# A change to a kernel

A Trainium2 kernel in raw Bass. Each change is traced through the code before it is run; then its result is given, and at the end why.

## The inputs

From the reference program:

~~~python
D_MODEL = 1024
BATCH = 1
SEQ = 256
DEPTH = 2
GRID_W = 64
CTX_LEN = 256
HEAD_DIM = 64
ROPE_BASE = 10000.0
EPS = 1e-6
NEG_INF = -1e30
ATTN_SCALE = HEAD_DIM ** -0.5
Q_BLOCK = 128
CHUNK = 128
A_GROUPS = 4
A_GROUP_DIM = 128
A_WIDTH = A_GROUPS * A_GROUP_DIM
B_HEADS = 4
B_QK_WIDTH = 2 * B_HEADS * HEAD_DIM
B_V_DIM = 2 * HEAD_DIM
B_V_WIDTH = B_HEADS * B_V_DIM
KV_START = 2 * A_WIDTH + B_QK_WIDTH
EVEN_IN = 2 * A_WIDTH + 2 * B_QK_WIDTH + B_V_WIDTH
EVEN_OUT = A_WIDTH + B_V_WIDTH
C_HEADS = 16
C_KV_HEADS = 4
C_GROUP = C_HEADS // C_KV_HEADS
WINDOW = 128
C_Q_WIDTH = C_HEADS * HEAD_DIM
C_KV_WIDTH = C_KV_HEADS * HEAD_DIM
C_IN = C_Q_WIDTH + 2 * C_KV_WIDTH
FFN_HIDDEN = ((8 * D_MODEL + 3 * 256 - 1) // (3 * 256)) * 256
N_EVEN = (DEPTH + 1) // 2
N_ODD = DEPTH // 2
CHUNK_2 = 64
SWA_HEADS = 8
SWA_KV_HEADS = 2
SWA_GROUP = SWA_HEADS // SWA_KV_HEADS
SWA_WINDOW = 128
SWA_WIN_CHUNKS = (SWA_WINDOW + CHUNK_2 - 1) // CHUNK_2
RWKV_HEADS = 4
RWKV_W_RANK = 64
def setup_inputs(seed=0):
    out = dict(first_inputs(seed))
    for name, value in second_inputs(seed + 1).items():
        if name != "x":
            out[name + "_2"] = value
    return out
def setup_inputs(seed=0):
    import zlib
    import numpy as np
    out = dict(_drawn_inputs(seed))
    spreads = {}
    factors = {'norm1_g': 4.962,
     'norm2_g': 4.889,
     'sgu_b': 2.839,
     'diff_lq1': 8.0,
     'diff_lk1': 2.965,
     'diff_lq2': 2.913,
     'diff_subln_g': 6.918,
     'odd_sink': 8.0,
     'swa_sinks_2': 8.0,
     'rwkv_w_up_2': 4.546,
     'rwkv_a0_2': 8.0,
     'rwkv_k_k_2': 6.424,
     'rwkv_k_a_2': 4.824,
     'rwkv_gn_g_2': 5.117,
     'rwkv_gn_b_2': 8.0,
     'gate_bias_2': 4.828,
     'router_b_2': 5.618}
    for name, (base, spread) in spreads.items():
        noise = np.random.default_rng([zlib.crc32(name.encode()), seed]).standard_normal(out[name].shape)
        drawn = base * np.exp(spread * noise) if base else spread * noise
        out[name] = __import__('jax').numpy.asarray(drawn.astype(out[name].dtype))
    for name, factor in factors.items():
        out[name] = (out[name] * factor).astype(out[name].dtype)
    return out
~~~

## The kernel

This version passes the check below. Parts that the changes do not touch are left out, as marked.

~~~python
from contextlib import ExitStack
from itertools import product
import numpy as np
import concourse.bass as bass
from concourse import mybir
F32 = mybir.dt.float32
F32R = mybir.dt.float32r
U32 = mybir.dt.uint32
ALU = mybir.AluOpType
ACT = mybir.ActivationFunctionType
AX_X = mybir.AxisListType.X
P = 128
D = 1024
KD = D // P
T = 256
TC = 256
TT = T + TC
HD = 64
SCALE = HD ** -0.5
FH = 11
# ... lines 21 to 36 stand in the diff
AHEAD = 4
# ... lines 38 to 43 left out
ALPHA = 4.0 ** 0.25
# ... lines 45 to 62 left out
    at, out = 0, {}
# ... lines 64 to 81 left out
    half = j % 32 < 16
# ... lines 83 to 105 left out
    low = (r // 2 == c64 // 2) & (r > c64)
    high = (r // 2 == c64 // 2) & (r < c64)
# ... lines 108 to 157 left out
    assert sum(n for kind, n in order if kind == "gate") == len(PAIRS) * KD
    assert sum(n for kind, n in order if kind == "branch") == len(PAIRS)
    return order
def stream_plan():
    blocks, starts, projections = [], [], []
# ... lines 163 to 171 left out
        for kk in range(KD):
# ... lines 173 to 178 left out
        for kk in range(KD):
# ... lines 180 to 182 left out
        for kk in range(KD):
# ... lines 184 to 206 left out
    for half in range(2):
# ... lines 208 to 216 left out
    for half in range(2):
# ... lines 218 to 224 left out
        for kk in range(KD):
# ... lines 226 to 228 left out
        for kk in range(KD):
# ... lines 230 to 233 left out
        for kind, n in mixer_fill():
# ... lines 235 to 263 left out
def build(nc, stream, experts, params, consts, xin, final_rows, out):
    with ExitStack() as ctx:
        def sb(name, *shape, dt=F32):
            return ctx.enter_context(nc.sbuf_tensor(name, [P, *shape], dt))
        def sem(name):
            return ctx.enter_context(nc.semaphore(name))
# ... lines 270 to 277 left out
        with ExitStack() as late:
            late.enter_context(nc.sbuf_tensor("under_late", [P, (RING + 2 * SPLIT) * CHUNK * P + KD * TT + NPAR + CO["rot"][0]], F32))
            LAST = late.enter_context(nc.sbuf_tensor("LAST", [P, 2, D], F32))
            XEB = late.enter_context(nc.sbuf_tensor("XEB", [P, KD, P], F32))
            HB = late.enter_context(nc.sbuf_tensor("HB", [P, FH, H], F32))
        with ExitStack() as rounding:
            rounding.enter_context(nc.sbuf_tensor("under_rounded", [P, (RING + 2 * SPLIT) * CHUNK * P], F32))
            XR = rounding.enter_context(nc.sbuf_tensor("XR", [P, KD, TT], F32R))
        slots = sb("slots", RING + 2 * SPLIT, CHUNK * P)
        X = sb("X", KD, TT)
# ... lines 288 to 292 left out
        idx8 = sb("idx8", 2, 8, dt=U32)
        with ExitStack() as feed_forward:
            def ffb(name, *shape, dt=F32):
                return feed_forward.enter_context(nc.sbuf_tensor(name, [P, *shape], dt))
            AH, AL = ffb("AH", KD, TT, dt=F32R), ffb("AL", KD, TT, dt=F32R)
            HH, HL = ffb("HH", FH, TT, dt=F32R), ffb("HL", FH, TT, dt=F32R)
            SQ, RS = ffb("SQ", KD, TT), ffb("RS", TT)
            TMP = ffb("TMP", 2, TT)
        with ExitStack() as projecting:
            PH = projecting.enter_context(nc.sbuf_tensor("PH", [P, KD, TT], F32R))
            projecting.enter_context(nc.sbuf_tensor("gap0", [P, 4096], F32))
            CL = projecting.enter_context(nc.sbuf_tensor("CL", [P, KD, TT], F32R))
            CH1 = projecting.enter_context(nc.sbuf_tensor("CH1", [P, KD, T], F32R))
            PL = projecting.enter_context(nc.sbuf_tensor("PL", [P, KD, TT], F32R))
        with ExitStack() as routing:
            def rtb(name, *shape, dt=F32):
# ... lines 309 to 325 stand in the diff
            ZO = ending.enter_context(nc.sbuf_tensor("ZO", [P, 2, D], F32))
# ... lines 327 to 329 left out
        PHN, PLN, CLN = narrow(PH), narrow(PL), narrow(CL)
        EARLY_HI, EARLY_LO = (buffer[:, :, NARROW:NARROW + T + 2] for buffer in (AH, AL))
        SHIFT_COL, GAIN_COL = T, T + 1
        A = sb("A", KD, TT)
        S = sb("S", SCR)
        bank = [ctx.enter_context(nc.psum_tensor(f"bank{i}", [P, 512], F32)) for i in range(8)]
        NORM, ADA = bank[6], bank[7]
# ... lines 337 to 343 left out
        def pr(name, a=0, b=None):
            lo, hi = PO[name]
            return par[:, lo + a:(hi if b is None else lo + b)]
        def cn(name, a=0, b=None):
            lo, hi = CO[name]
# ... lines 349 to 368 left out
        ident, sel8 = cn("ident"), cn("sel8").rearrange("p (e c) -> p e c", e=8)
# ... lines 370 to 427 left out
        IDXF, CWT = small(130, 4), view(RT0, 2, 8)
# ... lines 429 to 437 stand in the diff
            return PLACE_MORE[:, t, rank:rank + 1] if side and rank < 3 else PLACE[:, t, rank:rank + 1]
        def weight_of(i, t):
            rank = TILES[i][1]
# ... lines 441 to 444 left out
            return bank[2 * half + side]
# ... lines 446 to 453 stand in the diff
            return bank[2 * (q % 2) + (1 - side if alone(k) else side)]
# ... lines 455 to 457 left out
        pair_loaded = [sem(f"pair_loaded{i}") for i in range(PAIR_SLOTS)]
        pair_hi, pair_taken, pair_begun = sem("pair_hi"), sem("pair_taken"), sem("pair_begun")
# ... lines 460 to 492 left out
        router_mm, route_tables, slot_mm, slot_kept = sem("router_mm"), sem("route_tables"), sem("slot_mm"), sem("slot_kept")
# ... lines 494 to 500 stand in the diff
        e_down, e_yh, e_yl, e_sum = sem("expert_down"), sem("expert_yh"), sem("expert_yl"), sem("expert_sum")
        place_kept, last_in, z_var, z_root, z_out = sem("place_kept"), sem("last_in"), sem("z_var"), sem("z_root"), sem("z_out")
# ... lines 503 to 569 left out
        def _(sp):
# ... lines 571 to 583 left out
            for n in range(RING, CHUNKS):
                if n == 4 * RING - 1:
                    sp.dma_start(par[:, FIRST_PAR:], params[:, FIRST_PAR:]).then_inc(tables_in, 16)
                    sp.dma_start(con[:, FIRST_CON:], consts[:, FIRST_CON:]).then_inc(tables_in, 16)
                slot_left(n - RING)
                sp.dma_start(ring[:, n % RING, :], stream[n]).then_inc(w_loaded[n % RING], 16)
            def half_left(p):
                k, r = divmod(p, TILE_PAIRS)
                i = next(i for i, _, kind in sides(k) if kind is HALF)
                if r in UNIT_AT:
                    sp.wait_ge(e_unit, unit_count(k, UNIT_AT[r], i))
                elif r == TILE_PAIRS - 1:
# ... lines 596 to 607 stand in the diff
                elif s < RING:
                    for at in (s, s + 1):
                        slot_left(CHUNKS - 1 - (CHUNKS - 1 - at) % RING)
                else:
# ... lines 612 to 625 stand in the diff
                    cols = slice(half * 512, (half + 1) * 512)
                    sp.dma_start(out[t, :, cols], ZO[:, t, cols]).then_inc(out_done, 16)
            sp.wait_ge(out_done, 16 * 4)
        @block.tensor
        def _(pe):
# ... lines 631 to 660 left out
            def split_tile(o, hi, lo, k, fresh=False, hidden=False):
                for kk in range(k):
# ... lines 663 to 668 left out
                    first = n % CHUNK == 0
# ... lines 670 to 951 left out
            def passes(p, at, w, o, hi, lo, start, stop, begins):
                s = split_pair(p) % PAIR_SPLIT
                ins = pe.matmul(o, hi, WHE[:, s, at:at + w], start=start, stop=False)
                if begins:
# ... lines 956 to 961 stand in the diff
                pe.matmul(bank[5][:, 0:P], ONES[:, :], BEFORE[:, :], start=True, stop=True).then_inc(slot_mm, 1)
                rw = pr("router_w").rearrange("p (k e) -> p k e", k=KD)
                for kk in range(KD):
# ... lines 965 to 1009 stand in the diff
                    for t in range(2):
                        ins = pe.matmul(b[:, c * count * P:(c + 1) * count * P], src[:, t, at:at + P],
# ... lines 1012 to 1028 stand in the diff
                for t in range(2):
                    ins = pe.matmul(b[:, T:T + 1], PICK[:, t, i % 2, :].bitcast(F32), weight_of(i, t), start=t == 0, stop=t == 1)
                ins.then_inc(e_spread, 1)
# ... lines 1032 to 1090 left out
            def pair_step(k, r, i, side, kind):
                p, q = TILE_PAIRS * k + r, min(r // 4, UNITS - 1)
                if r < 22:
                    per = 2 if q < UNITS - 1 else 4
# ... lines 1095 to 1118 stand in the diff
                            pe.wait_ge(e_hl, units_to(k, q - 2))
                    elif r >= 22:
                        for b in (2 * r - 44, 2 * r - 43):
                            if b == 0 and alone(k):
                                pe.wait_ge(e_hidden, units_to(k, UNITS - 2))
                            if b == 0 and not alone(k):
                                pe.wait_ge(e_hl, units_to(k, UNITS - 2))
# ... lines 1126 to 1132 stand in the diff
                        pe.wait_ge(pair_loaded[p % PAIR_SLOTS], 16 * (p // PAIR_SLOTS + 1))
                    for i, side, kind in sides(k):
                        if kind is FULL or alone(k):
                            pair_step(k, r, i, side, kind)
                            if side == 0 and not alone(k):
                                for n in gathers_at(k, r):
                                    gather(hosted, n)
# ... lines 1140 to 1149 stand in the diff
                    if r == last_turn(k):
                        hidden_turned(k, UNITS - 1)
# ... lines 1152 to 1156 left out
                    if r == 29 and k + 1 < len(ROUNDS):
                        for i, _, _ in sides(k + 1):
# ... lines 1159 to 1169 stand in the diff
                if early is None:
# ... lines 1171 to 1434 left out
        def _(act):
            st = dict(u=0, a=0, t=0, g=0, tmp=0, c=0, h=0, ada=0, p=0, pair=0, early=0)
            def f(o, i, fn, **kw):
                return nc.scalar.activation(o, i, fn, **kw)
# ... lines 1439 to 1648 left out
            def pairs_to(upto):
                while st["pair"] < upto:
                    s = st["pair"]
                    p = pair_of(s)
                    act.wait_ge(pair_loaded[p % PAIR_SLOTS], 16 * (p // PAIR_SLOTS + 1))
                    if s >= PAIR_SPLIT:
                        act.wait_ge(pair_begun, s - PAIR_SPLIT + 2)
                    f(WHE[:, s % PAIR_SPLIT, :], pair(p), ACT.Copy).then_inc(pair_hi, 1)
                    st["pair"] += 1
            def gathered(g, n):
                count = GATHERS[g][1]
                act.wait_ge(e_gathered, gathered_units(g) + n + 1)
                blocks = 4 // count
                at = blocks * (n % (2 * count))
                f((XEH if n < 2 * count else XEL)[:, at:at + blocks, 0:count, :],
                  gathered_bank(g, n)[:, :].rearrange("p (a b c) -> p a b c", a=blocks, b=count), ACT.Copy).then_inc(e_xe, 1)
# ... lines 1665 to 1671 left out
            def hidden_silu(k, q):
                for i, side, kind in sides(k):
                    w = P if kind is HALF else unit_width(q)
                    act.wait_ge(e_unit, unit_count(k, q, i))
                    f(hidden_slot(q, side)[:, 0:w], unit_bank(q, side)[:, 0:w], ACT.Silu).then_inc(e_silu, 1)
            def weighted_high(k, half):
                for i, side, kind in sides(k):
                    w = T if kind is HALF else 512
                    act.wait_ge(e_kept, i + 1)
# ... lines 1681 to 1686 stand in the diff
                    if r in UNIT_AT:
                        hidden_silu(k, UNIT_AT[r])
                    if r in turned_at(k):
                        hidden_high(k, turned_at(k)[r])
                    if r == last_turn(k):
                        hidden_high(k, UNITS - 1)
                    for n in gathers_at(k, r):
                        gathered(HOSTED[k], n)
                    if r == 27:
# ... lines 1696 to 1711 stand in the diff
                    f(ROOT[:, t:t + 1], MOMENTS[:, t, 1:2], ACT.Sqrt, bias=pr("eps5_scaled")).then_inc(z_root, 1)
            act.wait_ge(cond_in, 16)
            act.wait_ge(rows_clear, 1)
            f(cs[:, 6:6 + 8 * KD].rearrange("p (k i) -> p k i", i=8)[:, :, 0:2], pr("cvec").rearrange("p (k i) -> p k i", i=2),
              ACT.Silu).then_inc(silu_c, 1)
# ... lines 1717 to 1815 left out
        def _(dve):
            V = nc.vector
            st = dict(u=0, a=0, g=0, tmp=0, chain=0, c=0, h=0, p=0, pair=0)
            def link(ins):
                st["chain"] += 1
                ins.then_inc(dve_chain, 1)
                dve.wait_ge(dve_chain, st["chain"])
# ... lines 1823 to 2092 left out
            def low_to(upto):
                while st["c"] < min(upto, CHUNKS):
                    c, s = st["c"], split_index(st["c"])
                    dve.wait_ge(w_hi, s + 1)
                    V.tensor_tensor(WL[:, s % SPLIT, :], ring[:, c % RING, :], WH[:, s % SPLIT, :].bitcast(F32),
                                    ALU.subtract).then_inc(w_taken, 1)
                    st["c"] += 1
            def hidden_low(q, tt):
                dve.wait_ge(h_hi, st["h"] + q + 1)
                hh, hl = (HH, HL) if tt == TT else (HHN, HLN)
# ... lines 2103 to 2109 stand in the diff
                V.tensor_copy(LGT[0:8, :], bank[6][0:8, 0:T]).then_inc(router_kept, 1)
# ... lines 2111 to 2133 left out
            def rank():
# ... lines 2135 to 2138 left out
                V.tensor_copy(IDXS[:, :], idx8[:, 0, :]).then_inc(ranked, 1)
# ... lines 2140 to 2146 left out
                ins.then_inc(ranks_ready, 1)
# ... lines 2148 to 2154 stand in the diff
                    dve.wait_ge(e_spread, i - 1)
                for t in range(2):
                    if TILES[i][3] is FULL:
                        ins = V.tensor_scalar(PICK[:, t, i % 2, :], SLOT[:, :], place(i, t), None, ALU.is_equal)
                    else:
                        for g in range(2):
                            ins = V.tensor_scalar(PICK[:, t, i % 2, g * H:(g + 1) * H], SLOT[:, 0:H], place(i, t), None,
                                                  ALU.is_equal)
                ins.then_inc(e_pick, 1)
            def pairs_to(upto):
                while st["pair"] < upto:
                    s = st["pair"]
                    dve.wait_ge(pair_hi, s + 1)
                    V.tensor_tensor(WLE[:, s % PAIR_SPLIT, :], pair(pair_of(s)), WHE[:, s % PAIR_SPLIT, :].bitcast(F32),
                                    ALU.subtract).then_inc(pair_taken, 1)
                    st["pair"] += 1
            def weights():
                dve.wait_ge(top_e, 1)
                link(V.tensor_scalar(EE[:, 2:4], EE[:, 0:2], 1.0, None, ALU.add))
                link(V.reciprocal(EE[:, 4:6], EE[:, 2:4]))
                link(V.tensor_tensor(EE[:, 6:8], EE[:, 4:6], EE[:, 0:2], ALU.mult))
                for t in range(2):
                    V.tensor_scalar(OH[:, 0, :], IDXS[:, :], IDXF[:, 2 * t:2 * t + 1], EE[:, 4 + t:5 + t],
                                    ALU.is_equal, ALU.mult)
# ... lines 2179 to 2193 stand in the diff
                V.scalar_tensor_tensor(PLACE[:, 0, :], KEPT[:, 0:8], 1.0, MASK[:, 0, :], ALU.add, ALU.mult)
# ... lines 2195 to 2208 stand in the diff
                if TILES[i][3] is FULL:
                    V.tensor_copy(CE[:, i % 4, :], b[:, 0:T])
                else:
                    for g in range(2):
                        V.tensor_scalar(CE[:, half_slot(i, g), :], b[:, 0:T], cn("blk64")[:, g * H:g * H + 1], None, ALU.mult)
                V.tensor_scalar(WEIGHT[:, i % 4:i % 4 + 1], b[:, T:T + 1], 1.0 / ALPHA, None, ALU.mult).then_inc(e_kept, 1)
# ... lines 2215 to 2233 left out
            def weighted_low(k, half):
                for i, side, kind in sides(k):
                    w = T if kind is HALF else 512
                    cols = slice(half * w, (half + 1) * w)
                    dve.wait_ge(e_yh, down_count(k, half, i))
# ... lines 2239 to 2273 stand in the diff
                            token_stats(0, t)
                weighted_low(k, 1)
            def token_stats(half, t):
                dve.wait_ge(e_sum, 2 * half + t + 1)
                return V.bn_stats(STATS[:, 2 * t + half, :], bank[4 + 2 * half + t][:, :])
# ... lines 2279 to 2285 stand in the diff
                dve.wait_ge(last_in, 16)
# ... lines 2287 to 2752 left out
FIRST_EXPERT = FFN_START[6]
# ... lines 2754 to 2759 left out
def read_count(c):
    return sum(min(c + 1, hi) - lo + (c >= hi) for lo, hi in WHOLE if lo <= c)
# ... lines 2762 to 2767 stand in the diff
    return TURNED_AT if alone(k) else TURNED_SOONER
def tiles_of(k):
# ... lines 2770 to 2775 stand in the diff
    return [(i, side, kind) for i, (n, _, side, kind) in enumerate(TILES) if n == k]
# ... lines 2777 to 2787 left out
def gathers_at(k, r):
    if k not in HOSTED:
        return ()
    units = 4 * GATHERS[HOSTED[k]][1]
    if alone(k):
        return (r - 24,) if 24 <= r < 24 + units else ()
    return (2 * (r - 23), 2 * (r - 23) + 1) if 23 <= r < 27 else ()
def host_of(g):
    return next(k for k, hosted in HOSTED.items() if hosted == g)
# ... lines 2797 to 2803 stand in the diff
def pair_of(s):
    n, r = divmod(s, TILE_PAIRS)
# ... lines 2806 to 2810 left out
def split_limit(k, ahead):
    rounds = split_rounds()
    if k not in rounds:
        return TILE_PAIRS * sum(n < k for n in rounds)
    at = TILE_PAIRS * rounds.index(k)
    stretch = TILE_PAIRS if k + 1 not in rounds else ahead
    return at + min(ahead, stretch)
def half_slot(i, g):
    return i % 4 if g == 0 else 4 + i // 8
def gathered_units(g):
# ... lines 2821 to 2828 stand in the diff
def split_index(c):
    return c - sum(hi - lo for lo, hi in WHOLE if lo < c)
def kernel(**inputs):
# ... lines 2832 to 2852 left out
    def put(name, v):
        lo, hi = PO[name]
# ... lines 2855 to 2884 left out
        lo, hi = PO[f"fbias_{l}"]
# ... lines 2886 to 2890 left out
    experts = stream[FIRST_EXPERT:].reshape(-1, 2, P, CHUNK * P).transpose(0, 2, 1, 3).reshape(-1, P, 2 * CHUNK * P)
# ... lines 2892 to 2900 left out
~~~

## The check

Each version is built for the chip and then run in the instruction-level simulator with its race detector on. The run must end, and the outputs must be finite and agree with the reference within bounds. A version can fail by a data race, a semaphore race, a deadlock, NaN or inf, wrong values, a read of memory that it has not written, or a refusal by the build. The simulator fills memory that was never written with NaN and refuses most reads of bytes that still belong to an earlier tile.

## Change 1, to the kernel above

~~~diff
--- before.py
+++ after.py
@@ -21,16 +21,17 @@
 HID = 2 * FH * P
 EXPERTS = 8
 FULL, HALF = "full", "half"
-ROUNDS = ((0, (FULL, FULL)), (1, (FULL, FULL)), (2, (FULL, HALF)), (3, (FULL,)), (4, (FULL,)), (5, (FULL,)), (6, (FULL,)), (7, (HALF,)))
+ROUNDS = ((0, ()), (1, ()), (2, (FULL, HALF)), (3, (FULL,)), (4, (FULL,)), (5, (FULL,)), (6, (FULL,)), (7, (HALF,)))
 TILES = [(k, rank, 1 if kind is HALF else n, kind) for k, (rank, kinds) in enumerate(ROUNDS) for n, kind in enumerate(kinds)]
-HOSTED = {0: 1, 1: 2, 2: 3, 4: 4, 6: 5}
+HOSTED = {1: 0, 2: 1, 4: 2, 6: 3}
 H = P // 2
 UNITS = 6
 TILE_PAIRS = 33
 PAIR_SLOTS = 11
 PAIR_SPLIT = 4
 PAIRS_AHEAD = 3
-GATHERS = ((0, 2), (2, 2), (4, 2), (6, 2), (8, 2), (10, 1))
+GATHERS = ((0, 2), (2, 2), (4, 2), (6, 1))
+TOKEN_ROUNDS = 2
 CHUNK = 4
 RING = 11
 SPLIT = 6
@@ -309,17 +310,18 @@
                 return routing.enter_context(nc.sbuf_tensor(name, [P, *shape], dt))
             WHE, WLE = rtb("WHE", PAIR_SPLIT, 2 * CHUNK * P, dt=F32R), rtb("WLE", PAIR_SPLIT, 2 * CHUNK * P, dt=F32R)
             XTH, XTL = rtb("XTH", 2, D, dt=F32R), rtb("XTL", 2, D, dt=F32R)
+            rtb("apart", 32)
             XEH, XEL = rtb("XEH", KD, 2, P, dt=F32R), rtb("XEL", KD, 2, P, dt=F32R)
             HEH, HEL = rtb("HEH", 2, FH, P, dt=F32R), rtb("HEL", 2, FH, P, dt=F32R)
             HE, CE = rtb("HE", 4, 2 * P), rtb("CE", 6, T, dt=F32R)
-            rtb("under_router", 25728 - 24576)
+            rtb("under_router", 25728 - 24576 - 32)
             BEFORE, ONES, SLOT = rtb("BEFORE", P), rtb("ONES", P), rtb("SLOT", P)
             PICK = rtb("PICK", 2, 2, P, dt=F32R)
             MASK, PLACE = rtb("MASK", 2, EXPERTS), rtb("PLACE", 2, EXPERTS)
             PLACE_MORE = rtb("PLACE_MORE", 2, 3)
             RANKED, IDXS = rtb("RANKED", EXPERTS), rtb("IDXS", EXPERTS)
-            WEIGHT = rtb("WEIGHT", 4)
-            SAME, KEPT, COUNT = rtb("SAME", P, dt=F32R), rtb("KEPT", 32), rtb("COUNT", EXPERTS)
+            WEIGHT, SHARE = rtb("WEIGHT", 4), rtb("SHARE", 2, TOKEN_ROUNDS)
+            KEPT, COUNT = rtb("KEPT", 32), rtb("COUNT", EXPERTS)
             STATS, MOMENTS, ROOT = rtb("STATS", 4, 6), rtb("MOMENTS", 2, 2), rtb("ROOT", 2)
         with ExitStack() as ending:
             ending.enter_context(nc.sbuf_tensor("under_tokens", [P, 2 * KD * TT], F32))
@@ -429,9 +431,23 @@
         OH, LGT = view(RT0 + 320, 2, 8), view(RT0 + 384, T)
         def pair(p):
             return slots[:, pair_slot(p):pair_slot(p) + 2, :].rearrange("p a b -> p (a b)")
+        def token_bank(q, value, n):
+            count = unit_width(q) // P
+            return bank[4 * (1 - q % 2) + count * value + n][:, 0:T]
+        def token_down_bank(k, half, t):
+            return bank[2 - 2 * half + t if k == 0 or half == 0 else 4 + t]
+        def token_hidden(q, n):
+            return HE[:, 2 * (q % 2) + n, :]
+        def token_rows(x, kk):
+            return x[:, kk, :, :].rearrange("p a b -> p (a b)")
+        def token_sum(t, half):
+            at = 2 * (2 * half + t)
+            return X[:, at:at + 2, T:TT]
+        def by_halves(b):
+            return b[:, :].rearrange("p (a b) -> p a b", a=2)
         def gathered_bank(g, n):
-            if g == 0:
-                return bank[n % 2]
+            if over_tokens(host_of(g)):
+                return bank[6 + n % 2]
             return bank[(1, 3)[n % 2]] if alone(host_of(g)) else bank[2 + n % 2]
         def place(i, t):
             _, rank, side, _ = TILES[i]
@@ -446,8 +462,7 @@
         def hidden_slot(q, side):
             return HE[:, 2 * (q % 2) + side, :]
         def spread_bank(i):
-            j = i - first_tile(TILES[i][0])
-            return bank[j if i >= 2 else 2 + j]
+            return bank[i - first_tile(TILES[i][0])]
         def unit_width(q):
             return 2 * P if q < UNITS - 1 else P
         def turned_bank(k, q, side):
@@ -494,7 +509,11 @@
         mask_ready, count_mm, ranked, ranks_ready = sem("mask_ready"), sem("count_mm"), sem("ranked"), sem("ranks_ready")
         place_mm, mix_ready, e_xb = sem("place_mm"), sem("mix_ready"), sem("expert_xb")
         x_turned, xt_hi, xt_lo = sem("x_turned"), sem("xt_hi"), sem("xt_lo")
-        e_pick, e_gathered, e_xe, e_xl = (sem(f"expert_{n}") for n in ("pick", "gathered", "xe", "xl"))
+        e_pick, e_gathered, e_xe = (sem(f"expert_{n}") for n in ("pick", "gathered", "xe"))
+        t_xh, t_xl, t_down, t_kept = sem("token_xh"), sem("token_xl"), sem("token_down"), sem("token_kept")
+        t_begun = sem("token_sum_begun")
+        t_unit, t_silu, t_hidden = sem("token_unit"), sem("token_silu"), sem("token_hidden")
+        t_hh, t_hl = sem("token_hh"), sem("token_hl")
         e_spread, e_kept = sem("expert_spread"), sem("expert_kept")
         e_unit, e_silu, e_hidden = sem("expert_unit"), sem("expert_silu"), sem("expert_hidden")
         e_turned, e_hh, e_hl = sem("expert_turned"), sem("expert_hh"), sem("expert_hl")
@@ -596,12 +615,11 @@
                     sp.wait_ge(e_down, down_count(k, 1, i))
                 else:
                     sp.wait_ge(pair_read, half_read(p))
-            which = []
             for p in range(TILE_PAIRS * EXPERTS):
                 s = pair_slot(p)
                 if p >= PAIR_SLOTS:
                     left = p - PAIR_SLOTS
-                    if FULL in kinds_of(left):
+                    if left // TILE_PAIRS in split_rounds():
                         sp.wait_ge(pair_taken, split_pair(left) + 1)
                     if HALF in kinds_of(left):
                         half_left(left)
@@ -612,14 +630,15 @@
                     sp.wait_ge(n_mean, 3)
                 if p == 0:
                     sp.wait_ge(ranked, 1)
-                    which = [nc.values_load(idx8[0:1, 0, j:j + 1], engines=[mybir.EngineType.SP], min_val=0,
-                                            max_val=EXPERTS - 1,
-                                            skip_runtime_bounds_check_because="an index of one of the eight experts")
-                             for j in range(EXPERTS)]
                 k, r = divmod(p, TILE_PAIRS)
+                if r == 0:
+                    rank = ROUNDS[k][0]
+                    which = nc.values_load(idx8[0:1, 0, rank:rank + 1], engines=[mybir.EngineType.SP], min_val=0,
+                                           max_val=EXPERTS - 1,
+                                           skip_runtime_bounds_check_because="an index of one of the eight experts")
                 if k == 1 and r == 0:
                     sp.dma_start(LAST[:, :, :], final_rows).then_inc(last_in, 16)
-                sp.dma_start(pair(p), experts[bass.ds(which[ROUNDS[k][0]] * TILE_PAIRS + r, 1)]).then_inc(pair_loaded[p % PAIR_SLOTS], 16)
+                sp.dma_start(pair(p), experts[bass.ds(which * TILE_PAIRS + r, 1)]).then_inc(pair_loaded[p % PAIR_SLOTS], 16)
             for t in range(2):
                 for half in range(2):
                     sp.wait_ge(z_out, 2 * t + half + 1)
@@ -956,6 +975,11 @@
                     ins.then_inc(pair_begun, 1)
                 pe.matmul(o, lo, WHE[:, s, at:at + w], start=False, stop=False)
                 return pe.matmul(o, hi, WLE[:, s, at:at + w], start=False, stop=stop)
+            def turn_x(n):
+                t, dh = divmod(n, 2)
+                for c in range(4):
+                    ins = pe.transpose(bank[n][:, c * P:(c + 1) * P], X[:, 4 * dh + c, t * P:(t + 1) * P], ident)
+                ins.then_inc(x_turned, 1)
             def dispatch():
                 pe.wait_ge(gemm_free, st["u"])
                 pe.wait_ge(route_tables, 2)
@@ -965,45 +989,35 @@
                     pe.wait_ge(n_out, 2 * KD + kk + 1)
                     ins = pe.matmul(bank[6][0:EXPERTS, 0:T], rw[:, kk, :], X[:, kk, 0:T], start=kk == 0, stop=kk == KD - 1)
                 ins.then_inc(router_mm, 1)
-                def turn_x(t, dh):
-                    for c in range(4):
-                        ins = pe.transpose(bank[2 + 2 * t + dh][:, c * P:(c + 1) * P], X[:, 4 * dh + c, t * P:(t + 1) * P], ident)
-                    ins.then_inc(x_turned, 1)
-                turn_x(0, 0)
+                turn_x(0)
                 pe.wait_ge(router_kept, 1)
                 for t in range(2):
                     ins = pe.transpose(bank[7][:, 8 * t:8 * t + 8], LGT[0:8, t * P:(t + 1) * P], ident[0:8, 0:8])
                 ins.then_inc(router_turned, 1)
-                turn_x(0, 1)
-                turn_x(1, 0)
-                pe.wait_ge(slot_kept, 1)
-                turn_x(1, 1)
+                turn_x(1)
                 pe.wait_ge(mask_ready, 1)
                 for t in range(2):
                     ins = pe.matmul(bank[6][:, 0:EXPERTS], ONES[:, :], MASK[:, t, :], start=t == 0, stop=t == 1)
                 ins.then_inc(count_mm, 1)
+                turn_x(2)
                 pe.wait_ge(ranks_ready, 1)
                 pe.matmul(bank[6][:, 0:16], BEFORE[:, :], MASK[:, :, :].rearrange("p a b -> p (a b)"), start=True, stop=True)
                 pe.matmul(bank[6][:, 16:24], ONES[:, :], MASK[:, 0, :], start=True, stop=True).then_inc(place_mm, 1)
+                turn_x(3)
+                pe.wait_ge(slot_kept, 1)
+                pe.wait_ge(place_kept, 1)
             def gather(g, n):
                 first, count = GATHERS[g]
                 b, blocks = gathered_bank(g, n), 4 // count
                 if n == 0:
                     pe.wait_ge(e_pick, first + count)
-                if g == 0:
-                    if n == 0:
-                        pe.wait_ge(xt_hi, 4)
-                    if n == 4:
-                        pe.wait_ge(xt_lo, 4)
-                    if 2 <= n < 6:
-                        pe.wait_ge(e_xe, n - 1)
-                    elif n >= 6:
-                        pe.wait_ge(e_xl, n - 5)
+                if n < 2 and over_tokens(host_of(g)):
+                    pe.wait_ge(t_hl, UNITS * (host_of(g) + 1))
                 elif n < 2:
                     k = host_of(g)
                     pe.wait_ge(e_hl, units_to(k, UNITS - 2 if alone(k) and n == 0 else UNITS - 1))
                 else:
-                    pe.wait_ge(e_xe, moved_units(g) + n - 1)
+                    pe.wait_ge(e_xe, gathered_units(g) + n - 1)
                 src = XTH if n < 2 * count else XTL
                 for c in range(blocks):
                     at = (blocks * (n % (2 * count)) + c) * P
@@ -1012,17 +1026,16 @@
                                         PICK[:, t, 0:count, :].rearrange("p a b -> p (a b)"), start=t == 0, stop=t == 1)
                 ins.then_inc(e_gathered, 1)
             def own_sums():
+                pe.wait_ge(t_kept, 4 * TOKEN_ROUNDS)
                 for half, t in product(range(2), range(2)):
-                    for src in (XTH, XTL):
-                        pe.matmul(bank[4 + 2 * half + t][:, :], SAME[:, :], src[:, t, half * 512:(half + 1) * 512],
-                                  start=src is XTH, stop=False)
+                    pe.matmul(by_halves(bank[4 + 2 * half + t]), ident, token_sum(t, half), start=True, stop=False)
             def spread(i):
-                if i < 2:
-                    pe.wait_ge(mix_ready, 1)
+                k = TILES[i][0] - 1
+                if over_tokens(k):
+                    pe.wait_ge(t_hl, UNITS * (k + 1))
                 else:
-                    k = TILES[i][0] - 1
                     pe.wait_ge(e_yl, 2 * first_tile(k) + tiles_of(k))
-                    pe.wait_ge(e_pick, i + 1)
+                pe.wait_ge(e_pick, i + 1)
                 b = spread_bank(i)
                 for t in range(2):
                     pe.transpose(b[:, t * P:(t + 1) * P], PICK[:, t, i % 2, :].bitcast(F32), ident)
@@ -1095,24 +1108,68 @@
                     unit_pair(k, p, q, range((r - 4 * q) * per, (r - 4 * q + 1) * per), i, side, kind)
                 else:
                     down_pair(k, p, (2 * r - 44, 2 * r - 43), i, side, kind)
+            def token_unit(k, p, q, kks):
+                s, w = split_pair(p) % PAIR_SPLIT, 2 * unit_width(q)
+                for kk in kks:
+                    if k == 0 and q == 0:
+                        pe.wait_ge(t_xl, kk + 1)
+                    hi, lo = token_rows(XEH, kk), token_rows(XEL, kk)
+                    for value, n in product(range(2), range(unit_width(q) // P)):
+                        at = kk * w % 1024 + value * unit_width(q) + n * P
+                        o, wh, wl = token_bank(q, value, n), WHE[:, s, at:at + P], WLE[:, s, at:at + P]
+                        ins = pe.matmul(o, wh, hi, start=kk == 0, stop=False)
+                        if kk == kks[0] and value == 0 and n == 0:
+                            ins.then_inc(pair_begun, 1)
+                        pe.matmul(o, wh, lo, start=False, stop=False)
+                        ins = pe.matmul(o, wl, hi, start=False, stop=kk == KD - 1)
+                if kks[-1] == KD - 1:
+                    ins.then_inc(t_unit, 1)
+            def token_down(k, p, blocks):
+                for b in blocks:
+                    half, f = divmod(b, FH)
+                    if half == 0 and f % 2 == 0:
+                        pe.wait_ge(t_hl, UNITS * k + f // 2 + 1)
+                    for t in range(2):
+                        ins = passes(p, b % 2 * 512, 512, token_down_bank(k, half, t)[:, :], HEH[:, t, f, :], HEL[:, t, f, :],
+                                     f == 0, f == FH - 1, t == 0 and b == blocks[0])
+                        if f == FH - 1:
+                            ins.then_inc(t_down, 1)
+            def token_round(k):
+                for r in range(TILE_PAIRS):
+                    p, q = TILE_PAIRS * k + r, min(r // 4, UNITS - 1)
+                    if r == 4 * q and UNITS * k + q >= 2:
+                        pe.wait_ge(t_hl, UNITS * k + q - 1)
+                    if k == 0 and r == 4:
+                        pe.wait_ge(t_begun, 4)
+                        pe.wait_ge(xt_lo, 4)
+                    if k and r == 4:
+                        pe.wait_ge(t_kept, 4 * k)
+                    pe.wait_ge(pair_taken, split_pair(p) + 1)
+                    if r < 22:
+                        per = 2 if q < UNITS - 1 else 4
+                        token_unit(k, p, q, range((r - 4 * q) * per, (r - 4 * q + 1) * per))
+                    else:
+                        token_down(k, p, (2 * r - 44, 2 * r - 43))
+                    for n in gathers_at(k, r):
+                        gather(HOSTED[k], n)
+                    if r == 29:
+                        for i, _, _ in sides(k + 1):
+                            spread(i)
             def expert_round(k):
                 hosted = HOSTED.get(k)
                 for r in range(TILE_PAIRS):
                     p = TILE_PAIRS * k + r
                     q = min(r // 4, UNITS - 1)
                     if r == 0:
-                        pe.wait_ge(e_xe, moved_units(gather_of(first_tile(k)) + 1))
-                        if k == 0:
-                            pe.wait_ge(e_xl, 4)
+                        pe.wait_ge(e_xe, gathered_units(gather_of(first_tile(k)) + 1))
+                        pe.wait_ge(e_kept, first_tile(k + 1))
+                        if over_tokens(k - 1):
+                            pe.wait_ge(t_kept, 4 * k - 2)
                         else:
-                            pe.wait_ge(e_kept, first_tile(k + 1))
                             pe.wait_ge(e_yl, 2 * first_tile(k - 1) + tiles_of(k - 1))
                         if HALF in ROUNDS[k][1]:
                             pe.wait_ge(e_xb, sum(HALF in kinds for _, kinds in ROUNDS[:k + 1]))
-                    elif r == 4:
-                        if k == 0:
-                            pe.wait_ge(e_kept, 2)
-                    elif r < 22 and r == 4 * q:
+                    elif 4 < r < 22 and r == 4 * q:
                         if alone(k):
                             pe.wait_ge(e_hidden, units_to(k, q - 2))
                         else:
@@ -1126,7 +1183,7 @@
                             if b < FH and b % 2 == 0:
                                 pe.wait_ge(e_hl, units_to(k, b // 2))
                             if b == FH and hosted and not alone(k):
-                                pe.wait_ge(e_xe, moved_units(hosted + 1))
+                                pe.wait_ge(e_xe, gathered_units(hosted + 1))
                     if FULL in ROUNDS[k][1]:
                         pe.wait_ge(pair_taken, split_pair(p) + 1)
                     else:
@@ -1140,10 +1197,9 @@
                         else:
                             for n in HALF_STEPS.get(r, ()):
                                 pair_step(k, n, i, side, kind)
-                    if k == 0 and r == 2:
-                        spread(0)
-                        spread(1)
-                    if r == 3 and k:
+                    if r == 6 and over_tokens(k - 1):
+                        own_sums()
+                    if r == 3 and not over_tokens(k - 1):
                         back_to_tokens(k - 1)
                     if r in turned_at(k):
                         hidden_turned(k, turned_at(k)[r])
@@ -1159,11 +1215,11 @@
                             spread(i)
             def experts():
                 dispatch()
-                for n in range(8):
-                    gather(0, n)
-                own_sums()
                 for k in range(len(ROUNDS)):
-                    expert_round(k)
+                    if over_tokens(k):
+                        token_round(k)
+                    else:
+                        expert_round(k)
                 back_to_tokens(len(ROUNDS) - 1, (1,))
             def ffn_part(tt, ni=None, early=None):
                 ah, al, hh, hl = (AH, AL, HH, HL) if tt == TT else (AHN, ALN, HHN, HLN)
@@ -1681,6 +1737,31 @@
                     act.wait_ge(e_down, down_count(k, half, i))
                     f(YEH[:, i % 2, half * w:(half + 1) * w], down_bank(half, side)[:, 0:w], ACT.Copy,
                       scale=WEIGHT[:, i % 4:i % 4 + 1]).then_inc(e_yh, 1)
+            def tokens_high(n):
+                act.wait_ge(x_turned, n + 1)
+                f(XTH[:, n // 2, n % 2 * 512:(n % 2 + 1) * 512], bank[n][:, :], ACT.Copy).then_inc(xt_hi, 1)
+            def token_silu(k, q):
+                act.wait_ge(t_unit, UNITS * k + q + 1)
+                for n in range(unit_width(q) // P):
+                    ins = f(token_hidden(q, n), token_bank(q, 0, n), ACT.Silu)
+                ins.then_inc(t_silu, 1)
+            def token_high(k, q):
+                act.wait_ge(t_hidden, UNITS * k + q + 1)
+                for n in range(unit_width(q) // P):
+                    ins = f(HEH[:, :, 2 * q + n, :], token_hidden(q, n).rearrange("p (a b) -> p a b", a=2), ACT.Copy)
+                ins.then_inc(t_hh, 1)
+            def token_round(k):
+                for r in range(TILE_PAIRS):
+                    pairs_to(split_limit(k, r + 1 + PAIRS_AHEAD))
+                    if r in UNIT_AT:
+                        token_silu(k, UNIT_AT[r])
+                    if r in SPLIT_AT:
+                        token_high(k, SPLIT_AT[r])
+                    if k == 0 and r == 0:
+                        for n in range(4):
+                            f(token_sum(n // 2, n % 2), by_halves(bank[n]), ACT.Copy).then_inc(t_begun, 1)
+                    for n in gathers_at(k, r):
+                        gathered(HOSTED[k], n)
             def expert_round(k):
                 for r in range(TILE_PAIRS):
                     pairs_to(split_limit(k, r + 1 + PAIRS_AHEAD))
@@ -1696,16 +1777,18 @@
                         weighted_high(k, 0)
                 weighted_high(k, 1)
             def experts():
+                for j in range(KD):
+                    f(token_rows(XEH, j), SQ[:, j, 0:T], ACT.Identity, bias=pr("ln1b_1", j, j + 1)).then_inc(t_xh, 1)
                 for n in range(4):
-                    act.wait_ge(x_turned, n + 1)
-                    f(XTH[:, n // 2, n % 2 * 512:(n % 2 + 1) * 512], bank[2 + n][:, :], ACT.Copy).then_inc(xt_hi, 1)
+                    tokens_high(n)
                 act.wait_ge(top_v, 1)
                 f(EE[:, 0:2], EE[:, 0:2], ACT.Exp).then_inc(top_e, 1)
                 f(small(160, 1), pr("eps6"), ACT.Silu)
-                for n in range(4):
-                    gathered(0, n)
                 for k in range(len(ROUNDS)):
-                    expert_round(k)
+                    if over_tokens(k):
+                        token_round(k)
+                    else:
+                        expert_round(k)
                 f(small(160, 1), pr("eps6"), ACT.Sqrt)
                 for t in range(2):
                     act.wait_ge(z_var, t + 1)
@@ -2103,7 +2186,6 @@
                 V.tensor_tensor(hl[:, q, 0:tt], TMP[:, q % 2, 0:tt], hh[:, q, 0:tt].bitcast(F32), ALU.subtract).then_inc(h_lo, 1)
             def numbered():
                 dve.wait_ge(slot_mm, 1)
-                V.tensor_copy(SAME[:, :], ident)
                 V.tensor_scalar(SLOT[:, :], bank[5][:, 0:P], 1.0, None, ALU.add).then_inc(slot_kept, 1)
             def choose():
                 dve.wait_ge(router_mm, 1)
@@ -2148,7 +2230,7 @@
             def tokens_low(n):
                 dve.wait_ge(xt_hi, n + 1)
                 at = slice(n % 2 * 512, (n % 2 + 1) * 512)
-                V.tensor_tensor(XTL[:, n // 2, at], bank[2 + n][:, :], XTH[:, n // 2, at].bitcast(F32),
+                V.tensor_tensor(XTL[:, n // 2, at], bank[n][:, :], XTH[:, n // 2, at].bitcast(F32),
                                 ALU.subtract).then_inc(xt_lo, 1)
             def pick(i):
                 if i >= 2:
@@ -2179,15 +2261,72 @@
                     link(V.tensor_scalar(OH[:, 1, :], IDXS[:, :], IDXF[:, 2 * t + 1:2 * t + 2], EE[:, 6 + t:7 + t],
                                          ALU.is_equal, ALU.mult))
                     ins = V.tensor_tensor(CWT[:, t, :], OH[:, 0, :], OH[:, 1, :], ALU.add)
-                    if t == 0:
-                        link(ins)
-                ins.then_inc(mix_ready, 1)
+                    link(ins)
+                V.tensor_scalar(SHARE[:, :, :], CWT[:, :, 0:TOKEN_ROUNDS], 1.0 / ALPHA, None, ALU.mult).then_inc(mix_ready, 1)
+            def rows_low(j):
+                dve.wait_ge(t_xh, j + 1)
+                V.tensor_tensor(token_rows(XEL, j), X[:, j, 0:T], token_rows(XEH, j).bitcast(F32), ALU.subtract).then_inc(t_xl, 1)
+            def token_product(k, q):
+                dve.wait_ge(t_silu, UNITS * k + q + 1)
+                for n in range(unit_width(q) // P):
+                    ins = V.tensor_tensor(token_hidden(q, n), token_hidden(q, n), token_bank(q, 1, n), ALU.mult)
+                ins.then_inc(t_hidden, 1)
+            def token_low(k, q):
+                dve.wait_ge(t_hh, UNITS * k + q + 1)
+                for n in range(unit_width(q) // P):
+                    high = HEH[:, :, 2 * q + n, :].bitcast(F32)
+                    ins = V.tensor_tensor(HEL[:, :, 2 * q + n, :], token_hidden(q, n).rearrange("p (a b) -> p a b", a=2), high,
+                                          ALU.subtract)
+                ins.then_inc(t_hl, 1)
+            def token_kept(k, half):
+                dve.wait_ge(mix_ready, 1)
+                for t in range(2):
+                    dve.wait_ge(t_down, 4 * k + 2 * half + t + 1)
+                    if k:
+                        dve.wait_ge(t_kept, 4 * (k - 1) + 2 * half + t + 1)
+                    else:
+                        dve.wait_ge(t_begun, 2 * t + half + 1)
+                    V.scalar_tensor_tensor(token_sum(t, half), by_halves(token_down_bank(k, half, t)), SHARE[:, t, k:k + 1],
+                                           token_sum(t, half), ALU.mult, ALU.add).then_inc(t_kept, 1)
+            def token_round(k):
+                for r in range(TILE_PAIRS):
+                    pairs_to(split_limit(k, r + 1 + PAIRS_AHEAD))
+                    if k == 0 and r == 0:
+                        for n in range(4):
+                            tokens_low(n)
+                    if k == 0 and r == 5:
+                        weights()
+                    if r in UNIT_AT:
+                        token_product(k, UNIT_AT[r])
+                    if r in SPLIT_AT:
+                        token_low(k, SPLIT_AT[r])
+                    if r == 5:
+                        picks(k)
+                    if r == 28:
+                        token_kept(k, 0)
+                        following_rows(k)
+                    if r == 29:
+                        for i, _, _ in sides(k + 1):
+                            spread_kept(i)
+                token_kept(k, 1)
+            def picks(k):
+                if k in HOSTED:
+                    first, count = GATHERS[HOSTED[k]]
+                    for i in range(first, first + count):
+                        pick(i)
+            def following_rows(k):
+                for i, _, kind in sides(k + 1):
+                    if kind is HALF:
+                        dve.wait_ge(e_xe, gathered_units(HOSTED[k] + 1))
+                        V.tensor_tensor(XEB[:, :, :], XEH[:, :, i % 2, :].bitcast(F32), XEL[:, :, i % 2, :].bitcast(F32),
+                                        ALU.add).then_inc(e_xb, 1)
             def dispatch():
                 numbered()
                 choose()
-                tokens_low(0)
+                rows_low(0)
                 rank()
-                tokens_low(1)
+                for j in range(1, 4):
+                    rows_low(j)
                 dve.wait_ge(place_mm, 1)
                 V.tensor_copy(KEPT[:, 0:24], bank[6][:, 0:24]).then_inc(place_kept, 1)
                 dve.wait_ge(place_kept, 1)
@@ -2195,14 +2334,8 @@
                 link(V.scalar_tensor_tensor(PLACE[:, 1, :], KEPT[:, 8:16], 1.0, KEPT[:, 16:24], ALU.add, ALU.add))
                 link(V.tensor_tensor(PLACE[:, 1, :], PLACE[:, 1, :], MASK[:, 1, :], ALU.mult))
                 link(V.tensor_scalar(PLACE_MORE[:, :, :], PLACE[:, :, 0:3], -float(P), None, ALU.add))
-                pick(0)
-                pick(1)
-                tokens_low(2)
-                tokens_low(3)
-                for n in range(4, 8):
-                    dve.wait_ge(e_gathered, n + 1)
-                    V.tensor_copy(XEL[:, 2 * n - 8:2 * n - 6, :, :].rearrange("p a b c -> p (a b c)"),
-                                  gathered_bank(0, n)[:, :]).then_inc(e_xl, 1)
+                for j in range(4, KD):
+                    rows_low(j)
             def spread_kept(i):
                 dve.wait_ge(e_spread, i + 1)
                 b = spread_bank(i)
@@ -2239,35 +2372,22 @@
                     V.scalar_tensor_tensor(YEL[:, i % 2, cols], down_bank(half, side)[:, 0:w], WEIGHT[:, i % 4:i % 4 + 1],
                                            YEH[:, i % 2, cols].bitcast(F32), ALU.mult, ALU.subtract).then_inc(e_yl, 1)
             def expert_round(k):
-                following = sides(k + 1) if k + 1 < len(ROUNDS) else []
                 for r in range(TILE_PAIRS):
-                    if k == 0 and r == 0:
-                        pairs_to(3)
-                        weights()
                     pairs_to(split_limit(k, r + 1 + PAIRS_AHEAD))
-                    if k == 0 and r == 2:
-                        spread_kept(0)
-                        spread_kept(1)
                     if r in UNIT_AT:
                         hidden_product(k, UNIT_AT[r])
                     if r in turned_at(k):
                         expert_hidden_low(k, turned_at(k)[r])
-                    if r == 5 and k in HOSTED:
-                        first, count = GATHERS[HOSTED[k]]
-                        for i in range(first, first + count):
-                            pick(i)
+                    if r == 5:
+                        picks(k)
                     if r == last_turn(k):
                         expert_hidden_low(k, UNITS - 1)
                     if r == 27:
                         weighted_low(k, 0)
                     if r == 28:
-                        for i, _, kind in following:
-                            if kind is HALF:
-                                dve.wait_ge(e_xe, moved_units(HOSTED[k] + 1))
-                                V.tensor_tensor(XEB[:, :, :], XEH[:, :, i % 2, :].bitcast(F32), XEL[:, :, i % 2, :].bitcast(F32),
-                                                ALU.add).then_inc(e_xb, 1)
+                        following_rows(k)
                     if r == 29:
-                        for i, _, _ in following:
+                        for i, _, _ in sides(k + 1):
                             spread_kept(i)
                     if r == 31 and k == len(ROUNDS) - 1:
                         for t in range(2):
@@ -2279,7 +2399,10 @@
             def experts():
                 dispatch()
                 for k in range(len(ROUNDS)):
-                    expert_round(k)
+                    if over_tokens(k):
+                        token_round(k)
+                    else:
+                        expert_round(k)
                 for t in range(2):
                     link(token_stats(1, t))
                     V.bn_aggr(MOMENTS[:, t, :], STATS[:, 2 * t:2 * t + 2, :].rearrange("p a b -> p (a b)")).then_inc(z_var, 1)
@@ -2762,6 +2885,7 @@
 HALF_STEPS = {3: range(0, 4), 7: range(4, 8), 11: range(8, 12), 15: range(12, 16), 19: range(16, 20), 21: (20, 21),
               24: (22, 23, 24), 27: (25, 26, 27), 30: (28, 29, 30), 32: (31, 32)}
 UNIT_AT = {3: 0, 7: 1, 11: 2, 15: 3, 19: 4, 21: 5}
+SPLIT_AT = {4: 0, 8: 1, 12: 2, 16: 3, 20: 4, 22: 5}
 TURNED_AT = {5: 0, 9: 1, 13: 2, 17: 3, 21: 4}
 TURNED_SOONER = {5: 0, 9: 1, 13: 2, 17: 3, 20: 4}
 def turned_at(k):
@@ -2770,6 +2894,8 @@
     return len(ROUNDS[k][1])
 def alone(k):
     return tiles_of(k) == 1
+def over_tokens(k):
+    return tiles_of(k) == 0
 def first_tile(k):
     return sum(tiles_of(n) for n in range(k))
 def sides(k):
@@ -2797,7 +2923,7 @@
 def kinds_of(p):
     return ROUNDS[p // TILE_PAIRS][1]
 def split_rounds():
-    return [k for k, (_, kinds) in enumerate(ROUNDS) if FULL in kinds]
+    return [k for k, (_, kinds) in enumerate(ROUNDS) if FULL in kinds or over_tokens(k)]
 def split_pair(p):
     k, r = divmod(p, TILE_PAIRS)
     return TILE_PAIRS * split_rounds().index(k) + r
@@ -2821,8 +2947,6 @@
     return sum(4 * count for _, count in GATHERS[:g])
 def gather_of(i):
     return next(g for g, (first, count) in enumerate(GATHERS) if first <= i < first + count)
-def moved_units(g):
-    return gathered_units(g) - (4 if g else 0)
 def pair_slot(p):
     s = 2 * (p % PAIR_SLOTS)
     return s if s < RING - 1 else s + 1
~~~

### Trace

1. The diff, hunk by hunk.
 - Constants: rounds 0 and 1 lose their tiles; `HOSTED`, `GATHERS` and `TOKEN_ROUNDS` follow.
 - Routing space: `apart` (32) added, `under_router` cut by 32, `SAME` dropped, `SHARE` added.
 - Helpers: `token_bank`, `token_down_bank`, `token_hidden`, `token_rows`, `token_sum`; `gathered_bank` and `spread_bank` change.
 - Semaphores: `e_xl` goes, eleven `t_*` arrive.
 - SP: one index load per round; slot release by `split_rounds()`.
 - PE: `turn_x` in banks 0-3, new `gather`, `own_sums` and `spread` waits, `token_unit`, `token_down`, `token_round`.
 - ACT: `XEH` from `SQ`, `tokens_high`, `token_silu`, `token_high`, running sums in `X`.
 - DVE: `rows_low`, `token_product`, `token_low`, `token_kept`, `picks`, `following_rows`.
 - Module functions: `SPLIT_AT`, `over_tokens`; `moved_units` removed.

2. Tile numbering. `TILES` becomes 0 FULL and 1 HALF (round 2), 2 to 5 (rounds 3 to 6), 6 HALF (round 7). Round 1 gathers 0,1; round 2 gathers 2,3; round 4 gathers 4,5; round 6 gathers 6. Each precedes its use. Does `half_slot` collide? Tile 1 uses CE 1 and 4; tile 6 uses 2 and 4. Tile 6 is spread at round 6, after `back_to_tokens(2)` in round 3 has read slot 4, so the reuse is ordered.

3. Space. XTL ends at float 12288, XEH starts at 12320, XEL at 14368, HEH at 16416, HEL at 19232, HE at 22048, CE at 23072 to 24608. Adding 1120 gives 25728, as before. SAME frees 128 floats and SHARE takes 4.

4. `f(token_rows(XEH, j), SQ[:, j, 0:T], ...)` has no wait. Is SQ complete, and are the readers of the old HH/HL bytes finished? SQ spans 19456 to 23552 and does not overlap XEH. The lines that write SQ and X before the experts are left out; the bias `ln1b_1` matches an ACT normalization step, but the producer cannot be printed. Later HE and HEL writes over SQ depend on `t_unit`, hence on `t_xl` and `t_xh`, so those are ordered. `rows_low` comes after `choose`, which waits `router_mm`; PE waited `n_out` for all eight blocks first.

5. Dispatch. PE waits `router_kept`, `mask_ready` and `ranks_ready` between transposes. ACT waits for all four `x_turned` before `top_e`. Could this cycle? `weights`, the printed wait on `top_e`, moved to r=5 of round 0. DVE's printed ranking waits do not need ACT beyond `t_xh`, which ACT issues first. PE ends with `place_kept`, so banks 5 to 7 are free for unit 0 in banks 4-7.

6. Unit banks. q=0: 4-7; q=1: 0-3; q=4: 4-7; q=5: `4*(1-1)+value`, banks 0 and 1. At r=4 of round 0, PE waits `t_begun` 4 and `xt_lo` 4, covering all readers of banks 0-3. At r=20 it waits `t_hl` 6k+4, so units 0 to 3 are finished before banks 0 and 1 are reused. For k=1, q=0 the wait is 5, and unit 4 was the last user of 4-7.

7. Down banks. Index is `2-2*half+t` for k=0 or half 0: banks 2,3 then 0,1. In round 1 half 1 goes to 4,5. Banks 2,3 were last used by q=3, finished by the wait of step 6. Banks 0,1 follow q=5, covered by `t_hl` 6 at f=10. Round 1 at r=4 waits `t_kept` 4. Round 1 gathers use 6,7 after `t_hl` 12, and spreads use 0,1. No writer is left without its reader's release.

8. Layout. `at = kk*512 % 1024 + value*256 + n*128`, two kk per pair; for q=5, w=256 and four kk per pair. Gate precedes value, as `hidden_silu` reads `[0:w]` first. `wh.T @ hi` gives hidden by token; HEH `[:, t, f, :]` is then hidden by 128 tokens, the right stationary form. `2*q+n` ends at 10 for FH=11.

9. Split flow control. Round 1, r=22: ACT needs s up to 58, so `pair_begun` 56, which is pair 55, r=22. PE begins that pair after `t_hl` 10, waited at r=20, and 7 at the pair itself, not 12. `token_high(5)` follows, so the `t_hl` 12 wait at r=23 is met. At the round 0 end, s=35 needs 33, pair 32 begun. No cycle.

10. Sums. ACT increments `t_begun` at n = 2t+half, matching DVE's `2*t+half+1`. `t_down` and `t_kept` run half by half, t by t. X columns T:TT get eight distinct rows. `mix_ready` follows a linked CWT; its columns compare with `IDXS`, in rank order, so column k belongs to round k. Round 2 starts after `t_kept` 6 and `own_sums` at r=6 after 8; banks 6,7 were released by `e_xe` 8. `spread` lost `mix_ready`, but `e_pick` comes from DVE after the linked CWT writes.

11. Gather and SP. Token gathers overwrite XEH/XEL after all units of round 1; XTH/XTL were awaited at `xt_lo`. Slots are read only by ACT and DVE, and `pair_taken` releases them. Each round's expert index is loaded before its first copy, after `ranked`.

12. One pair has no order: ACT's `f(token_sum(...), by_halves(bank[n]))` and DVE's `tokens_low(n)` both read bank n at r=0. Is that a race? Both only read, and PE waits for both before overwriting. The Trainium skill's PSUM page says simultaneous ACT and DVE reads of one bank and quadrant collide on silicon. Both are released around `pair_hi` 4: DVE first does the WLE subtraction of the fourth pair, 1024 elements, while ACT starts bank 0 at once with 512-element copies, so ACT tends to run ahead. That is timing, not a wait. No bytes can change under either reader, yet a detector that counts reads against reads would object.

13. Forecast. Bank, buffer and semaphore chains close on printed waits. The riskiest new access is the reuse of banks 0-3 by unit 1, closed by `pe.wait_ge(t_begun, 4)` with `pe.wait_ge(xt_lo, 4)`. The remaining doubts are the unordered read pair and the hidden producer of SQ. A pass is the likelier result, a race the next.

Verdict before the run: it passes the check (chance of passing: 64 in 100).

### Result

The version failed with a data race.

~~~text
PsumBankConflict: PSUM bank conflict (core 0): DVE READ(bank0) and the earlier Activation READ(bank0) both use PSUM bank 0, partitions 0-31, and nothing orders them: the earlier instruction is Activation instruction #1429 and engine DVE is only synchronized with Activation instructions through #1428.
Prior Instruction I-23936 : ACT Activation out=[dt.float32@X_set+256:[[4096, 128], [512, 2], [1, 256]]] in=[dt.float32@bank0_set:[[512, 128], [1, 512]], 0, 1, 0] func=ActivationFunctionType.Copy  update:S[token_sum_begun]++1
Current Instruction I-30716 : DVE TensorTensor wait:S[xt_hi]>=1 out=[dt.float32r@XTL_set:[[2048, 128], [1, 512]]] in=[dt.float32@bank0_set:[[512, 128], [1, 512]], dt.float32@XTH_set:[[2048, 128], [1, 512]]] op=AluOpType.subtract  update:S[xt_lo]++1
~~~

## Trying a fix

Step 12 found this pair. Activation #1429, writing `X_set+256` and raising `token_sum_begun`, is the `t_begun` copy for n = 0; the DVE read is `tokens_low(0)`, whose `xt_hi` wait reaches only #1428. A repair must order banks 0 to 3 alike.

~~~diff
--- before.py
+++ after.py
@@ -2230,4 +2230,5 @@
             def tokens_low(n):
                 dve.wait_ge(xt_hi, n + 1)
+                dve.wait_ge(t_begun, n + 1)
                 at = slice(n % 2 * 512, (n % 2 + 1) * 512)
                 V.tensor_tensor(XTL[:, n // 2, at], bank[n][:, :], XTH[:, n // 2, at].bitcast(F32),
~~~

ACT raises `t_begun` once per bank in the order n = 0 to 3, so each DVE subtraction now follows both ACT reads of its bank. ACT reaches those copies after splitting pairs 0 to 3, which need no `pair_begun` and no wait on DVE's low parts, so no cycle appears. PE still waits for both counts before unit 1. No space changes. What remains is a fault hidden behind this one, chiefly in accesses to SQ or X whose earlier users are left out. Chance of passing: 77 in 100.

The patched version passed the check.

The run confirms that ordering the two bank reads removes the report; the patched version was not run on a chip. The patch cures the fault and gives up the overlap of ACT's copy and DVE's subtraction on the same bank. `act.wait_ge(xt_lo, n + 1)` before that copy is another place. One reading in the cause is false, "whose `xt_hi` wait reaches only #1428": `xt_hi` 1 reaches `tokens_high(0)`, and `pair_hi` 4 reaches #1428.

## Why change 1 failed

Two engines on one PSUM bank and quadrant must be ordered, reads included; the run's message applies that rule. The Trainium skill's PSUM page says a ScalarE read overlapping a VectorE read there raises `PSUM_COLLISION` and mostly returns wrong data. The hazard is real; whether these two overlap is timing. Before the change the turned rows stood in banks 2 to 5 and had one ACT read each, which `xt_hi` put before DVE's.

The trace in hindsight. Step 12 found the exact pair, then talked it down: "No bytes can change under either reader". That assumed reads are harmless, against the PSUM page the same step cites, where colliding reads return wrong data. It also wrote that such a detector "would object", yet step 13 forecast a pass. Step 6's `t_begun` and `xt_lo` waits are true, but they order PE behind the two readers and not the readers with each other.

Step 9 holds: in round 1 `gather(0, 0)` runs at r=23 and waits `t_hl` 12. Step 1 miscounts the semaphores: ten `t_*` arrive, not eleven, which has no bearing on the fault. Step 11's "Slots are read only by ACT and DVE" holds for rounds 0 and 1 but not for every round: in round 7 PE itself waits for `pair_loaded`, and for rounds with a HALF tile SP also calls `half_left`. This too has no bearing on the fault. Step 4's doubt over SQ is not what the run reported, and the patched version passed with that read as it was.

To carry over. When a change adds a second reader of the same PSUM bank and quadrant on another engine, look for a wait, or a chain of waits, that puts one reader after the other; a later writer waiting for both does not order them, and an expected head start is not a wait.
